# A change to a kernel

A Trainium2 kernel in Tile. Each change is traced through the code before it is run; then its result is given, and at the end why.

## The inputs

From the reference program:

~~~python
D_MODEL = 1024
BATCH = 1
SEQ = 512
DEPTH = 2
N_MIXERS = 2
EPS = 1e-6
ATTN_HEADS = 16
ATTN_KV_HEADS = 4
ATTN_HEAD_DIM = D_MODEL // ATTN_HEADS
ATTN_GROUP = ATTN_HEADS // ATTN_KV_HEADS
WINDOW = 128
BLOCK = 128
ROPE_THETA = 500000.0
ROPE_DIM = ATTN_HEAD_DIM // 4
Q_W = ATTN_HEADS * ATTN_HEAD_DIM
KV_W = ATTN_KV_HEADS * ATTN_HEAD_DIM
MEM_LEN = 256
MEM_HEADS = 4
MEM_HEAD_DIM = 128
MEM_W = MEM_HEADS * MEM_HEAD_DIM
LRU_WIDTH = D_MODEL
LRU_BLOCKS = 8
LRU_BLOCK_DIM = LRU_WIDTH // LRU_BLOCKS
LRU_C = 8.0
CONV_WIDTH = 4
CONV_LEFT = (CONV_WIDTH - 1) // 2
ATTN_IN_W = Q_W + 2 * KV_W + MEM_W
LRU_IN_W = 2 * LRU_WIDTH + MEM_W
MIX_OUT_W = Q_W + MEM_W
D_FF = 4 * D_MODEL
NEG = -1e30
kernel_name = "hybrid_window_gqa_rglru_memxattn_encoder"
_drawn_inputs = setup_inputs
def setup_inputs(seed: int = 0) -> dict:
    key = jax.random.key(seed)
    ks = jax.random.split(key, 24)
    n_attn = (DEPTH + N_MIXERS - 1) // N_MIXERS
    n_lru = DEPTH // N_MIXERS
    f32 = jnp.float32
    def nrm(k, shape, scale):
        return jax.random.normal(k, shape, f32) * scale
    u = jax.random.uniform(ks[20], (n_lru, 2, LRU_WIDTH), f32, minval=0.9, maxval=0.999)
    s = u ** (1.0 / LRU_C)
    lam = jnp.log(s) - jnp.log1p(-s)
    positions = (jnp.arange(SEQ, dtype=jnp.int32)[None, :]
                 + jax.random.randint(ks[21], (BATCH, 1), 0, 1024, dtype=jnp.int32))
    return {
        "x": nrm(ks[0], (BATCH, SEQ, D_MODEL), 1.0),
        "mem": nrm(ks[1], (BATCH, MEM_LEN, D_MODEL), 1.0),
        "positions": positions,
        "mix_norm": 1.0 + nrm(ks[2], (DEPTH, D_MODEL), 0.05),
        "mlp_norm": 1.0 + nrm(ks[3], (DEPTH, D_MODEL), 0.05),
        "mem_norm": 1.0 + nrm(ks[4], (D_MODEL,), 0.05),
        "final_norm": 1.0 + nrm(ks[5], (D_MODEL,), 0.05),
        "w_mem_kv": nrm(ks[6], (DEPTH, D_MODEL, 2 * MEM_W), D_MODEL ** -0.5),
        "w_out": nrm(ks[7], (DEPTH, MIX_OUT_W, D_MODEL), MIX_OUT_W ** -0.5),
        "w_up": nrm(ks[8], (DEPTH, D_MODEL, D_FF), D_MODEL ** -0.5),
        "w_down": nrm(ks[9], (DEPTH, D_FF, D_MODEL), D_FF ** -0.5),
        "attn_w_in": nrm(ks[10], (n_attn, D_MODEL, ATTN_IN_W), D_MODEL ** -0.5),
        "attn_sinks": nrm(ks[11], (n_attn, ATTN_HEADS), 0.5),
        "lru_w_in": nrm(ks[12], (n_lru, D_MODEL, LRU_IN_W), D_MODEL ** -0.5),
        "lru_conv_w": nrm(ks[13], (n_lru, CONV_WIDTH, LRU_WIDTH), CONV_WIDTH ** -0.5),
        "lru_conv_b": nrm(ks[14], (n_lru, LRU_WIDTH), 0.02),
        "lru_wa": nrm(ks[15], (n_lru, 2, LRU_BLOCKS, LRU_BLOCK_DIM, LRU_BLOCK_DIM), LRU_BLOCK_DIM ** -0.5),
        "lru_ba": nrm(ks[16], (n_lru, 2, LRU_WIDTH), 0.02),
        "lru_wx": nrm(ks[17], (n_lru, 2, LRU_BLOCKS, LRU_BLOCK_DIM, LRU_BLOCK_DIM), LRU_BLOCK_DIM ** -0.5),
        "lru_bx": nrm(ks[18], (n_lru, 2, LRU_WIDTH), 0.02),
        "lru_lambda": lam,
    }
def setup_inputs(seed=0):
    import zlib
    import numpy as np
    out = dict(_drawn_inputs(seed))
    spreads = {}
    factors = {'mem_norm': 8.0,
     'attn_sinks': 24.929,
     'lru_ba': 64.0,
     'lru_bx': 61.561,
     'lru_conv_b': 3.362}
    for name, (base, spread) in spreads.items():
        noise = np.random.default_rng([zlib.crc32(name.encode()), seed]).standard_normal(out[name].shape)
        drawn = base * np.exp(spread * noise) if base else spread * noise
        out[name] = __import__('jax').numpy.asarray(drawn.astype(out[name].dtype))
    for name, factor in factors.items():
        out[name] = (out[name] * factor).astype(out[name].dtype)
    return out
~~~

## The kernel

This version passes the check below. Parts that the changes do not touch are left out, as marked.

~~~python
from contextlib import ExitStack
import numpy as np
import concourse.bass as bass
import concourse.tile as tile
from concourse import mybir
from concourse._compat import with_exitstack
F32 = mybir.dt.float32
F32R = mybir.dt.float32r
I32 = mybir.dt.int32
AF = mybir.ActivationFunctionType
ALU = mybir.AluOpType
AX = mybir.AxisListType.X
PSUM = bass.MemoryType.PSUM
EPS = 1e-6
NEG = -1e30
S = 512
M = 256
D = 1024
KD = D // 128
NT = S // 128
MAGIC = 12582912.0
TWO_PI = 2.0 * np.pi
PI_BELOW = 3.141592
N_WTS = 208
C_MIX, C_MLP, C_MEM, C_FIN = 0, 16, 32, 40
C_CW, C_CB, C_BA, C_BX, C_LAM = 48, 80, 88, 104, 120
C_FREQ, C_SIGN, C_HPI, C_END = 136, 137, 138, 139
AHEAD_W = 250
AHEAD_E = 300
AHEAD_R = 60
AHEAD_T = 60
RAWS = 10
FIN_AT = 5
PRODUCTS = (1, 6, 7, 5, 3, 2, 4)
def two_pi_parts():
    parts, rest = [], TWO_PI
    for _ in range(3):
        e = np.floor(np.log2(rest)) - 6
        p = np.floor(rest / 2.0 ** e) * 2.0 ** e
        parts.append(float(p))
        rest -= p
    parts.append(float(np.float32(rest)))
    return parts
@with_exitstack
def trunk(ctx: ExitStack, tc, xT_d, memT_d, wts_d, cols_d, ident_d, mask_d, pos_d, sink_d, outT_d, out_d, order):
    nc = tc.nc
    V, A, T = nc.vector, nc.scalar, nc.tensor
    const = ctx.enter_context(tc.tile_pool(name="const", bufs=1))
    wp = ctx.enter_context(tc.tile_pool(name="wp", bufs=3))
    P = nc.gpsimd
    st = ctx.enter_context(tc.tile_pool(name="st", bufs=2))
    ps_m = ctx.enter_context(tc.tile_pool(name="ps_m", bufs=3, space=PSUM))
    ps_a = ctx.enter_context(tc.tile_pool(name="ps_a", bufs=2, space=PSUM))
    cols = const.tile([128, C_END], F32, name="cols")
    ident = const.tile([128, 128], F32, name="ident")
    ones = const.tile([128, 128], F32, name="ones")
    mask = const.tile([128, 384], F32, name="mask")
    sink = const.tile([128, 16], F32, name="sink")
    nsink = const.tile([128, 16], F32, name="nsink")
    m_bc = const.tile([128, M], F32, name="m_bc")
    m_col = const.tile([128, 2], F32, name="m_col")
    xall = const.tile([128, KD, S], F32, name="xT")
    xT = [xall[:, c] for c in range(KD)]
    def ahead(n):
        return tc.high_priority(offset=n)
    def col(i):
        return cols[:, i:i + 1]
    fetched = []
    def load_w(*key):
        if fetched:
            return split_w(*fetched.pop(0), key)
        return split_w(*fetch_w(), key)
    def fetch_w(pool=None):
        raw = (pool or wp).tile([128, 1024], F32, tag="raw", name="raw")
        nc.sync.dma_start(out=raw, in_=wts_d[fetch_n[0]])
        fetch_n[0] += 1
        return (raw,)
    fetch_n = [0]
    def split_w(raw, key):
        order.append(key)
        h = wp.tile([128, 1024], F32R, tag="wh", name="wh")
        l = wp.tile([128, 1024], F32R, tag="wl", name="wl")
        with ahead(AHEAD_W):
            A.copy(out=h, in_=raw)
            V.tensor_tensor(out=l, in0=raw, in1=h.bitcast(F32), op=ALU.subtract)
        return h, l
    def mm3(out, lhsT, rhs, start, stop):
        T.matmul(out, lhsT=lhsT[0], rhs=rhs[0], start=start, stop=False)
        T.matmul(out, lhsT=lhsT[0], rhs=rhs[1], start=False, stop=False)
        T.matmul(out, lhsT=lhsT[1], rhs=rhs[0], start=False, stop=stop)
    def part(pair, *idx):
        return (pair[(slice(None), 0) + idx], pair[(slice(None), 1) + idx])
    def wcol(w, i, n=128):
        return (w[0][:, i * n:(i + 1) * n], w[1][:, i * n:(i + 1) * n])
    def tok(t):
        return slice(t * 128, (t + 1) * 128)
    def mtile(n=S, name="mm"):
        return ps_m.tile([128, n], F32, tag="mm", name=name)
    def split(dst, src):
        A.copy(out=dst[0], in_=src)
        V.tensor_tensor(out=dst[1], in0=src, in1=dst[0].bitcast(F32), op=ALU.subtract)
    def split_scaled(dst, src, g):
        A.activation(out=dst[0], in_=src, func=AF.Copy, scale=g)
        V.scalar_tensor_tensor(out=dst[1], in0=src, scalar=g, in1=dst[0].bitcast(F32),
                               op0=ALU.mult, op1=ALU.subtract)
    def add_square(acc, src, first):
        if first:
            A.activation(out=acc, in_=src, func=AF.Square)
        else:
            sq = st.tile([128, S], F32, tag="sq", name="sq")[:, :src.shape[-1]]
            A.activation(out=sq, in_=src, func=AF.Square)
            V.tensor_tensor(out=acc, in0=acc, in1=sq, op=ALU.add)
    def rstd_of(acc, n, bc, pool=None):
        with ahead(AHEAD_R):
            r = rstd_cols([acc], n)
            nt = n // 128
            dg = (pool or st).tile([128, 4, 128], F32, tag="dg" if pool else "sq", name="dg")
            for t in range(nt):
                V.tensor_scalar(out=dg[:, t, :], in0=ident, scalar1=r[:, t:t + 1], scalar2=None, op0=ALU.mult)
            pb = ps_a.tile([128, S], F32, tag="pv", name="ps_bc", bufs=1)
            T.matmul(pb[:, :n], lhsT=ones, rhs=dg[:, :nt, :].rearrange("p t c -> p (t c)"), start=True, stop=True)
            A.copy(out=bc, in_=pb[:, :n])
        return r
    def rstd_cols(accs, n):
        nt = n // 128
        ps = ps_a.tile([128, S], F32, tag="pv", name="ps_ss", bufs=1)
        for t in range(nt):
            for i, acc in enumerate(accs):
                T.matmul(ps[:, t:t + 1], lhsT=acc[:, tok(t)], rhs=ones[:, 0:1], start=i == 0, stop=i == len(accs) - 1)
        v = st.tile([128, 4], F32, tag="v", name="v")[:, :nt]
        q = st.tile([128, 4], F32, tag="q", name="q")[:, :nt]
        r = st.tile([128, 4], F32, tag="r", name="r")[:, :nt]
        V.tensor_scalar(out=v, in0=ps[:, :nt], scalar1=1.0 / D, scalar2=EPS, op0=ALU.mult, op1=ALU.add)
        A.activation(out=q, in_=v, func=AF.Sqrt)
        V.reciprocal(out=r, in_=q)
        V.scalar_tensor_tensor(out=q, in0=r, scalar=-0.5, in1=r, op0=ALU.mult, op1=ALU.mult)
        V.tensor_tensor(out=q, in0=q, in1=v, op=ALU.mult)
        V.scalar_tensor_tensor(out=r, in0=q, scalar=1.5, in1=r, op0=ALU.add, op1=ALU.mult)
        return r
    def norm_in(pool, gcol):
        h = []
        acc = st.tile([128, S], F32, tag="acc", name="acc", bufs=1)
        for c in range(KD):
            t = pool.tile([128, 2, S], F32R, tag="h", name="h", bufs=KD)
            split_scaled(part(t), xT[c], col(gcol + c))
            add_square(acc, xT[c], c == 0)
            h.append(t)
        bc = st.tile([128, S], F32, tag="bc", name="bc", bufs=1)
        return h, rstd_of(acc, S, bc), bc
    def norm_full(pool, gcol):
        acc = st.tile([128, S], F32, tag="acc", name="acc", bufs=1)
        for c in range(KD):
            add_square(acc, xT[c], c == 0)
        bc = st.tile([128, S], F32, tag="bc", name="bc", bufs=1)
        rstd_of(acc, S, bc)
        h = []
        for c in range(KD):
            x = st.tile([128, S], F32, tag="sq", name="xn")
            V.scalar_tensor_tensor(out=x, in0=xT[c], scalar=col(gcol + c), in1=bc, op0=ALU.mult, op1=ALU.mult)
            t = pool.tile([128, 2, S], F32R, tag="h", name="h", bufs=KD)
            split(part(t), x)
            h.append(t)
        return h
    def proj(w, h, name):
        ps = mtile(S, name)
        for k in range(KD):
            mm3(ps, wcol(w, k), part(h[k]), k == 0, k == KD - 1)
        return ps
    def add_x(c, ps, cut=slice(0, S)):
        with ahead(AHEAD_E):
            V.tensor_tensor(out=xT[c][:, cut], in0=xT[c][:, cut], in1=ps, op=ALU.add)
    def w_out_group(l, row, o):
        for n2 in range(4):
            w = load_w("o", f"w_out{l}", row, n2 * 256)
            for n in range(2):
                ps = mtile(S, "ps_o")
                for k in range(4):
                    mm3(ps, wcol(w, n * 4 + k), part(o[k]), k == 0, k == 3)
                add_x(n2 * 2 + n, ps)
    def load_mem(pool, bufs=KD):
        raws, hs = [], []
        for c in range(KD):
            raw = pool.tile([128, M], F32, tag="mraw", name="mraw", bufs=bufs)
            nc.sync.dma_start(out=raw, in_=memT_d[c])
            raws.append(raw)
        for c in range(KD):
            t = pool.tile([128, 2, M], F32R, tag="memH", name="memH", bufs=KD)
            split_scaled(part(t), raws[c], col(C_MEM + c))
            hs.append(t)
        return raws, hs
    def mkv_tiles(pool):
        return ([pool.tile([128, 2, M], F32R, tag="mkh", name="mkh", bufs=4) for _ in range(4)],
                [pool.tile([128, 2, S], F32R, tag="mvh", name="mvh", bufs=2) for _ in range(2)])
    def mem_kv(l, pool, memH, mkh, mvh, stats=None, after_load=lambda: None):
        for i in range(4):
            w = load_w("s", f"w_mem{l}", i * 128)
            after_load()
            ps = ps_a.tile([128, M], F32, tag=("sc", "pt")[i % 2], name="ps_mk")
            for k in range(KD):
                mm3(ps, wcol(w, k), part(memH[k]), k == 0, k == KD - 1)
            if i == 0 and stats:
                stats()
            t = pool.tile([128, M], F32, tag="mkf", name="mkf", bufs=2)
            with ahead(AHEAD_E):
                V.tensor_tensor(out=t, in0=ps, in1=m_bc, op=ALU.mult)
            split(part(mkh[i]), t)
        for i in range(2):
            ps = [mtile(256, "ps_mv") for _ in range(2)]
            for half in range(2):
                w = load_w("m", f"w_mem{l}", half * 512, 512 + i * 256)
                after_load()
                for t in range(2):
                    for k in range(4):
                        mm3(ps[t], part(memH[half * 4 + k], tok(t)), wcol(w, k, 256), half == 0 and k == 0,
                            half == 1 and k == 3)
            for t in range(2):
                with ahead(AHEAD_E):
                    split_scaled(part(mvh[t], slice(i * 256, (i + 1) * 256)), ps[t], m_col[:, t:t + 1])
    def mem_attn(pool, w_in, col0, mkh, mvh, h, bc, o, bufs=2):
        for hd in range(4):
            ps = proj(load_w("s", w_in, col0 + hd * 128), h, "ps_mq")
            q = pool.tile([128, 2, S], F32R, tag="mq", name="mq", bufs=2)
            if bc is None:
                split_scaled(part(q), ps, 128.0 ** -0.5)
            else:
                qf = pool.tile([128, S], F32, tag="mqf", name="mqf", bufs=2)
                V.scalar_tensor_tensor(out=qf, in0=ps, scalar=128.0 ** -0.5, in1=bc, op0=ALU.mult, op1=ALU.mult)
                split(part(q), qf)
            p = pool.tile([128, NT, M], F32, tag="mp", name="mp", bufs=2)
            nm = pool.tile([128, NT], F32, tag="mnm", name="mnm", bufs=2)
            sm = pool.tile([128, NT], F32, tag="msm", name="msm", bufs=2)
            for g in range(2):
                sc = ps_a.tile([128, 2, M], F32, tag="sc", name="sc")
                for t2 in range(2):
                    mm3(sc[:, t2, :], part(q, tok(g * 2 + t2)), part(mkh[hd]), True, True)
                V.tensor_reduce(out=nm[:, g * 2:g * 2 + 2], in_=sc, axis=AX, op=ALU.max, negate=True)
                for t2 in range(2):
                    t = g * 2 + t2
                    A.activation(out=p[:, t, :], in_=sc[:, t2, :], func=AF.Exp, bias=nm[:, t:t + 1], scale=1.0,
                                 accum_out=sm[:, t:t + 1])
            V.reciprocal(out=sm, in_=sm)
            for t in range(NT):
                A.activation(out=p[:, t, :], in_=p[:, t, :], func=AF.Copy, scale=sm[:, t:t + 1])
            op = ps_a.tile([128, S], F32, tag="pv", name="pv", bufs=1)
            for m in range(2):
                pt = ps_a.tile([128, S], F32, tag="pt", name="pt")
                for t in range(NT):
                    T.transpose(pt[:, tok(t)], p[:, t, tok(m)], ident)
                ptr = pool.tile([128, 2, S], F32R, tag="mpt", name="mpt", bufs=2)
                split(part(ptr), pt)
                mm3(op, part(mvh[m], tok(hd)), part(ptr), m == 0, m == 1)
            split(part(o[hd]), op)
    class Quad:
        def __init__(self, pool, mat, k0, n0, first=False):
            self.a, self.pool, self.first = {}, pool, first
            self.key = ("q", mat, k0, n0)
        def raw(self, i, j):
            if (i, j) not in self.a:
                t = fetch_w(None if self.first or (i, j) == (0, 1) else self.pool)[0]
                order.append(self.key + (i, j))
                self.a[i, j] = t
            return self.a[i, j]
        def operand(self, i):
            a = self.raw
            if i == 1:
                a(0, 0), a(1, 0), a(1, 1)
                op = split_raw(a(0, 0))
                with ahead(AHEAD_W):
                    P.tensor_tensor(out=a(0, 0), in0=a(0, 0), in1=a(1, 0), op=ALU.add)
                    self.n = self.pool.tile([128, 1024], F32, tag="raw", name="wsum")
                    P.tensor_tensor(out=self.n, in0=a(0, 0), in1=a(1, 1), op=ALU.add)
            elif i == 6:
                op = split_raw(self.n)
                a(0, 1)
                with ahead(AHEAD_W):
                    P.tensor_tensor(out=a(1, 0), in0=a(1, 0), in1=a(1, 1), op=ALU.add)
            elif i == 7:
                op = split_raw(a(0, 0))
            elif i == 5:
                op = split_raw(a(1, 0))
                with ahead(AHEAD_W):
                    P.tensor_tensor(out=self.n, in0=self.n, in1=a(0, 1), op=ALU.add)
            else:
                op = split_raw({3: self.n, 2: a(0, 1), 4: a(1, 1)}[i])
            return op
    def split_raw(raw):
        h = wp.tile([128, 1024], F32R, tag="wh", name="wh")
        l = wp.tile([128, 1024], F32R, tag="wl", name="wl")
        with ahead(AHEAD_W):
            A.copy(out=h, in_=raw)
            V.tensor_tensor(out=l, in0=raw, in1=h.bitcast(F32), op=ALU.subtract)
        return h, l
    def blocks_of(pool):
        return {n: pool.tile([128, 4, 256], F32, tag=f"b{n}", name=f"b{n}", bufs=1) for n in (11, 12, 21, 22, 0)}
    def activations(pool, tag, b, bufs):
        def factor(i, fine=False):
            t = pool.tile([128, 2, 4, 256], F32R, tag=tag, name=tag, bufs=bufs)
            src = b[{1: 11, 6: 0, 7: 12, 5: 11, 3: 22, 2: 21, 4: 0}[i]]
            with ahead(AHEAD_T):
                if i == 4:
                    V.tensor_tensor(out=b[0], in0=b[0], in1=b[21], op=ALU.subtract)
                for k in (((0, 2), (2, 4)) if i == 1 else ((0, 4),)):
                    k = slice(*k)
                    h, l, x = t[:, 0, k], t[:, 1, k], src[:, k]
                    if i == 6:
                        A.activation(out=h, in_=x, func=AF.Copy, scale=-1.0)
                        V.scalar_tensor_tensor(out=l, in0=x, scalar=-1.0, in1=h.bitcast(F32), op0=ALU.mult,
                                               op1=ALU.subtract)
                    else:
                        split((h, l), x)
                if i == 1:
                    V.tensor_tensor(out=b[11], in0=b[11], in1=b[12], op=ALU.subtract)
                    V.tensor_tensor(out=b[0], in0=b[22], in1=b[11], op=ALU.add)
                    V.tensor_tensor(out=b[12], in0=b[22], in1=b[12], op=ALU.subtract)
            return t
        return factor
    def seven(quads, factor, taken):
        x, y, z = {}, {}, {}
        for i in PRODUCTS:
            t = factor(i)
            for q, w in enumerate(quads):
                wh, wl = w.operand(i)
                if i in (1, 2, 7):
                    {1: x, 2: y, 7: z}[i][q] = seven_bank()
                bank = (x if i in (1, 6, 5, 3) else y if i == 2 else z)[q]
                for p in range(2):
                    out = bank[:, p * 256:(p + 1) * 256]
                    for k in range(4):
                        c = slice((p * 4 + k) * 128, (p * 4 + k + 1) * 128)
                        first, last = i in (1, 2, 7) and p == 0 and k == 0, p == 1 and k == 3
                        T.matmul(out, lhsT=wh[:, c], rhs=t[:, 0, k], start=first, stop=False,
                                 skip_group_check=True)
                        T.matmul(out, lhsT=wh[:, c], rhs=t[:, 1, k], start=False, stop=False,
                                 skip_group_check=True)
                        T.matmul(out, lhsT=wl[:, c], rhs=t[:, 0, k], start=False, stop=last,
                                 skip_group_check=True)
                with ahead(AHEAD_E):
                    taken(q, i, bank.rearrange("p (a t) -> p a t", a=2))
    n_bank = [0]
    def seven_bank():
        n_bank[0] += 1
        if n_bank[0] % 5 < 3:
            return mtile(S, "ps_7")
        return ps_a.tile([128, S], F32, tag=("sc", "pt")[n_bank[0] % 2], name="ps_7")
    HALVES = (slice(0, 256), slice(256, 512))
    def mlp(l, extra=None):
        hpm = tc.tile_pool(name=f"hm{l}", bufs=7, side="right")
        hm = hpm.__enter__()
        with tc.tile_pool(name=f"raws{l}", bufs=RAWS) as rp, tc.tile_pool(name=f"mlp{l}", bufs=2) as up:
            b = blocks_of(up)
            acc = st.tile([128, S], F32, tag="acc", name="acc", bufs=1)
            for c in range(KD):
                for t in range(2):
                    A.activation(out=b[(11, 12, 21, 22)[c % 2 * 2 + t]][:, c // 2], in_=xT[c][:, HALVES[t]],
                                 func=AF.Copy, scale=col(C_MLP + 8 * l + c))
                add_square(acc, xT[c], c == 0)
            bc = st.tile([128, S], F32, tag="bc", name="bc", bufs=1)
            make = activations(hm, "h7", b, 7)
            h = {}
            def h_of(i):
                if i not in h:
                    h[i] = make(i)
                    if i == 1:
                        rstd_of(acc, S, bc)
                return h[i]
            def emit_up(g):
                if g == 0:
                    for i in PRODUCTS:
                        h_of(i)
                b.update(blocks_of(up))
                def taken(q, i, bank):
                    k = slice(q * 2, q * 2 + 2)
                    if i in (1, 6):
                        A.copy(out=b[{1: 11, 6: 21}[i]][:, k], in_=bank)
                    elif i == 5:
                        A.copy(out=b[22][:, k], in_=bank)
                        finish(22, k, zs[q], True)
                    elif i == 7:
                        zs[q] = bank
                    else:
                        finish({3: 12, 2: 11, 4: 21}[i], k, bank, i != 3)
                def finish(n, k, bank, more):
                    u = b[n][:, k]
                    if more:
                        V.tensor_tensor(out=u, in0=bank, in1=u, op=ALU.add)
                        bank = u
                    half = bc[:, HALVES[n % 10 - 1]].rearrange("p (o t) -> p o t", o=1).to_broadcast([128, 2, 256])
                    V.scalar_tensor_tensor(out=u, in0=bank, scalar=0.0, in1=half,
                                           op0=ALU.max if n < 20 else ALU.min, op1=ALU.mult)
                    A.activation(out=u, in_=u, func=AF.Square)
                zs = {}
                seven([Quad(rp, f"w_up{l}", 0, g * 8 + q * 4, g + q == 0) for q in range(2)], h_of, taken)
            def emit_down(g):
                def taken(q, i, bank):
                    if i == 7:
                        zs[q] = bank
                    for n in {1: (11,), 6: (21,), 7: (), 5: (22, 220), 3: (12,), 2: (11,), 4: (21,)}[i]:
                        src = bank
                        if n == 220:
                            n, src = 22, zs[q]
                        i0 = q * 4 + n // 10 - 1
                        dst = xall[:, i0:i0 + 3:2, HALVES[n % 10 - 1]]
                        V.tensor_tensor(out=dst, in0=dst, in1=src, op=ALU.add if n < 20 else ALU.subtract)
                zs = {}
                seven([Quad(rp, f"w_down{l}", g * 1024, q * 4) for q in range(2)],
                      activations(up, "u7", b, 2), taken)
            def emit_last():
                with tc.tile_pool(name="last", bufs=4, side="right") as lp:
                    u = {}
                    for n in (11, 21, 12, 22):
                        u[n] = lp.tile([128, 2, 4, 256], F32R, tag="ul", name="ul")
                        for k in range(2):
                            k = slice(2 * k, 2 * k + 2)
                            split((u[n][:, 0, k], u[n][:, 1, k]), b[n][:, k])
                    def down(w, half):
                        ps = mtile(256, "ps_d")
                        for k in range(KD):
                            mm3(ps, wcol(w, k), part(u[(11, 21)[k % 2] + half], k // 2), k == 0, k == KD - 1)
                        return ps
                    acc = st.tile([128, S], F32, tag="acc", name="acc", bufs=1)
                    for c in range(5):
                        w = load_w("s", f"w_down{l}", c * 128, 3 * 1024)
                        for half in range(2):
                            add_x(c, down(w, half), HALVES[half])
                        add_square(acc, xT[c], c == 0)
                    w = [load_w("s", f"w_down{l}", c * 128, 3 * 1024) for c in (5, 6, 7)]
                    for half in range(2):
                        cut = HALVES[half]
                        for c in (5, 6, 7):
                            add_x(c, down(w[c - 5], half), cut)
                            if half == 0 or c < 7:
                                add_square(acc[:, cut], xT[c][:, cut], False)
                        if half == 0:
                            final_first(acc, lp)
                    final_rest(acc, lp)
            for g in range(4):
                emit_up(g)
# ... lines 438 to 441 left out
                if g == 3 and l == 1:
                    emit_last()
                else:
                    emit_down(g)
    def final_first(acc, pool):
        cut = slice(0, 256)
        bc = pool.tile([128, 256], F32, tag="bcf", name="bcf")
        rstd_of(acc[:, cut], 256, bc, pool)
        for c in range(KD):
            V.scalar_tensor_tensor(out=xT[c][:, cut], in0=xT[c][:, cut], scalar=col(C_FIN + c), in1=bc,
                                   op0=ALU.mult, op1=ALU.mult)
            nc.sync.dma_start(out=outT_d[c], in_=xT[c][:, cut])
    def final_rest(acc, pool):
        cut = slice(256, S)
        sq = pool.tile([128, 256], F32, tag="bcf", name="sq7")
        A.activation(out=sq, in_=xT[7][:, cut], func=AF.Square)
        turned = [ps_a.tile([128, S], F32, tag=t, name="ps_out") for t in ("sc", "pt", "sc", "pt")]
        r = None
        for c in range(KD):
            A.activation(out=xT[c][:, cut], in_=xT[c][:, cut], func=AF.Copy, scale=col(C_FIN + c))
            if c == FIN_AT:
                r = rstd_cols([acc[:, cut], sq], 256)
            for t in range(2):
                T.transpose(turned[t * 2 + c // 4][:, tok(c % 4)], xT[c][:, tok(2 + t)], ident)
        for i in range(4):
            t, d = i // 2, i % 2
            o = pool.tile([128, S], F32, tag="fo", name="fo", bufs=4)
            if d == 0:
                A.activation(out=o, in_=turned[i], func=AF.Copy, scale=r[:, t:t + 1])
            else:
                V.tensor_scalar(out=o, in0=turned[i], scalar1=r[:, t:t + 1], scalar2=None, op0=ALU.mult)
            (nc.scalar if d == 0 else nc.sync).dma_start(out=out_d[tok(t), d * S:(d + 1) * S], in_=o)
    nc.gpsimd.memset(ones, 1.0)
    warm = const.tile([128, 1], F32, name="warm")
    A.activation(out=warm, in_=ones[:, 0:1], func=AF.Sqrt)
    nc.sync.dma_start(out=cols, in_=cols_d)
    nc.scalar.dma_start(out=ident, in_=ident_d)
    h_pool = tc.tile_pool(name="hp0", bufs=KD)
    hp = h_pool.__enter__()
    rope_pool = tc.tile_pool(name="ropet", bufs=2)
    rpt = rope_pool.__enter__()
    mkv_pool = tc.tile_pool(name="mkv0", bufs=1)
    kv0 = mkv_pool.__enter__()
    at_a = tc.tile_pool(name="at_a", bufs=1, side="right")
    ap = at_a.__enter__()
    mkh, mvh = mkv_tiles(kv0)
    with tc.tile_pool(name="memp", bufs=1) as mp:
        fetched.append(fetch_w())
        raws, memH = load_mem(mp)
        fetched.extend([fetch_w(), fetch_w()])
        x_left = list(range(KD))
        def load_x():
            if x_left:
                c = x_left.pop(0)
                nc.sync.dma_start(out=xT[c], in_=xT_d[c])
        def mem_stats():
            macc = mp.tile([128, M], F32, tag="macc", name="macc")
            for c in range(KD):
                add_square(macc, raws[c], c == 0)
            V.tensor_copy(out=m_col, in_=rstd_of(macc, M, m_bc))
        mem_kv(0, mp, memH, mkh, mvh, mem_stats, load_x)
    h, rcol, bc = norm_in(hp, C_MIX)
    om = ap.tile([128, 4, 2, S], F32R, tag="om", name="om")
    o_mem = [om[:, j] for j in range(4)]
    ma_pool = tc.tile_pool(name="ma0", bufs=2)
    mem_attn(ma_pool.__enter__(), "attn_in", 1536, mkh, mvh, h, bc, o_mem)
    nc.scalar.dma_start(out=mask, in_=mask_d)
    nc.scalar.dma_start(out=sink, in_=sink_d.partition_broadcast(128))
    V.tensor_scalar(out=nsink, in0=sink, scalar1=-1.0, scalar2=None, op0=ALU.mult)
    ck = rpt.tile([128, S], F32, name="ck", bufs=1)
    sk = rpt.tile([128, S], F32, name="sk", bufs=1)
    with tc.tile_pool(name="rope", bufs=1) as rp:
        posi = rp.tile([128, S], I32, name="posi")
        nc.sync.dma_start(out=posi, in_=pos_d.partition_broadcast(128))
        ang = rp.tile([128, S], F32, name="ang")
        kk = rp.tile([128, S], F32, name="kk")
        V.tensor_copy(out=ang, in_=posi)
        V.tensor_scalar(out=ang, in0=ang, scalar1=col(C_FREQ), scalar2=None, op0=ALU.mult)
        for unit in (4096.0, 1.0):
            V.tensor_scalar(out=kk, in0=ang, scalar1=1.0 / (TWO_PI * unit), scalar2=MAGIC, op0=ALU.mult, op1=ALU.add)
            V.tensor_scalar(out=kk, in0=kk, scalar1=-MAGIC, scalar2=None, op0=ALU.add)
            for p in two_pi_parts():
                V.scalar_tensor_tensor(out=ang, in0=kk, scalar=-p * unit, in1=ang, op0=ALU.mult, op1=ALU.add)
        V.tensor_scalar(out=ang, in0=ang, scalar1=PI_BELOW, scalar2=-PI_BELOW, op0=ALU.min, op1=ALU.max)
        A.activation(out=sk, in_=ang, func=AF.Sin)
        A.activation(out=ck, in_=ang, func=AF.Abs)
        A.activation(out=ck, in_=ck, func=AF.Sin, scale=-1.0, bias=col(C_HPI))
    V.scalar_tensor_tensor(out=sk, in0=sk, scalar=col(C_SIGN), in1=bc, op0=ALU.mult, op1=ALU.mult)
    V.tensor_tensor(out=ck, in0=ck, in1=bc, op=ALU.mult)
    HALF = (slice(0, 64), slice(64, 128))
    swap = [i ^ 8 for i in range(32)]
    ka, vv, qq = {}, {}, {}
    for g in range(2):
        for ab in range(2):
            ka[g, ab] = ap.tile([128, 2, S], F32R, tag="k", name="k", bufs=4)
    for t in range(NT):
        vv[t] = ap.tile([128, 2, 2, 192], F32R, tag="v", name="v", bufs=NT)
        nc.gpsimd.memset(vv[t][:, :, :, 64:128].bitcast(F32), 0.0)
    def rope(ps):
        t = rpt.tile([128, S], F32, tag="rt", name="rt")
        sh = rpt.tile([128, S], F32, tag="rs", name="rs")
        with ahead(AHEAD_E):
            V.tensor_tensor(out=t, in0=ps, in1=ck, op=ALU.mult)
            V.stream_shuffle(out=sh, in_=ps, mask=swap)
        V.tensor_tensor(out=sh, in0=sh, in1=sk, op=ALU.mult)
        V.tensor_tensor(out=t, in0=t, in1=sh, op=ALU.add)
        return t
    for g in range(2):
        t = rope(proj(load_w("s", "attn_in", 1024 + g * 128), h, "ps_k"))
        for ab in range(2):
            k, s = ka[g, ab], HALF[ab]
            for to in HALF:
                A.copy(out=k[to, 0], in_=t[s])
            for to in HALF:
                V.tensor_tensor(out=k[to, 1], in0=t[s], in1=k[s, 0].bitcast(F32), op=ALU.subtract)
    wv = [load_w("m", "attn_in", half * 512, 1280) for half in range(2)]
    for t in range(NT):
        ps = mtile(256, "ps_v")
        for k in range(KD):
            mm3(ps, part(h[k], tok(t)), wcol(wv[k // 4], k % 4, 256), k == 0, k == KD - 1)
        src = ps.rearrange("p (g a e) -> p g a e", g=2, a=2)
        for g in range(2):
            dst = [vv[t][:, i, g, :].rearrange("p (a e) -> p a e", a=3)[:, 0:3:2, :] for i in range(2)]
            with ahead(AHEAD_E):
                split_scaled(dst, src[:, g], rcol[:, t:t + 1])
    ma_pool.__exit__(None, None, None)
    mkv_pool.__exit__(None, None, None)
    at_b = tc.tile_pool(name="at_b", bufs=1, side="right")
    qp = at_b.__enter__()
    for g in range(2):
        for j in range(4):
            t = rope(proj(load_w("s", "attn_in", (g * 4 + j) * 128), h, "ps_q"))
            qq[g, j] = qp.tile([128, 2, S], F32R, tag="q", name="q", bufs=8)
            for ab in range(2):
                s, q = HALF[ab], qq[g, j][:, ab]
                A.copy(out=q[s], in_=t[s])
                V.tensor_tensor(out=q[HALF[1 - ab]], in0=t[s], in1=q[s].bitcast(F32), op=ALU.subtract)
    rope_pool.__exit__(None, None, None)
    h_pool.__exit__(None, None, None)
    def win_attn(g, pool, o):
        for n in range(NT):
            k0, k1 = max(0, n - 1), min(NT, n + 2)
            nk = (k1 - k0) * 128
            m0 = (k0 - n + 1) * 128
            op = ps_a.tile([128, S], F32, tag="pv", name="pv", bufs=1)
            for ab in range(2):
                p = pool.tile([128, 4, 384], F32, tag="p", name="p", bufs=3)
                nm = pool.tile([128, 4], F32, tag="nm", name="nm", bufs=3)
                sm = pool.tile([128, 4], F32, tag="sm", name="sm", bufs=3)
                dn = pool.tile([128, 4], F32, tag="dn", name="dn", bufs=3)
                c0 = g * 8 + ab * 4
                for j in range(4):
                    sc = ps_a.tile([128, S], F32, tag="sc", name="sc")[:, :nk]
# ... lines 595 to 597 left out
                    V.tensor_tensor_reduce(out=p[:, j, :nk], in0=sc, in1=mask[:, m0:m0 + nk],
                                           scale=-0.125, scalar=nsink[:, c0 + j:c0 + j + 1], op0=ALU.add, op1=ALU.min,
                                           accum_out=nm[:, j:j + 1])
                    A.activation(out=p[:, j, :nk], in_=p[:, j, :nk], func=AF.Exp, bias=nm[:, j:j + 1], scale=-1.0,
                                 accum_out=sm[:, j:j + 1])
                V.tensor_tensor(out=dn, in0=sink[:, c0:c0 + 4], in1=nm, op=ALU.add)
                A.activation(out=dn, in_=dn, func=AF.Exp)
                V.tensor_tensor(out=sm, in0=sm, in1=dn, op=ALU.add)
                V.reciprocal(out=sm, in_=sm)
                for j in range(4):
                    if ab:
                        A.activation(out=p[:, j, :nk], in_=p[:, j, :nk], func=AF.Copy, scale=sm[:, j:j + 1])
                    else:
                        V.tensor_scalar(out=p[:, j, :nk], in0=p[:, j, :nk], scalar1=sm[:, j:j + 1], scalar2=None,
                                        op0=ALU.mult)
                for kb in range(k0, k1):
                    pt = ps_a.tile([128, S], F32, tag="pt", name="pt")
                    for j in range(4):
                        T.transpose(pt[:, tok(j)], p[:, j, tok(kb - k0)], ident)
                    ptr = pool.tile([128, 2, S], F32R, tag="ptr", name="ptr", bufs=3)
# ... lines 618 to 622 left out
    at_c = tc.tile_pool(name="at_c", bufs=1, side="right")
    cp = at_c.__enter__()
    with tc.tile_pool(name="wa", bufs=2) as wa:
        o = [None, None]
        o[0] = cp.tile([128, 4, 2, S], F32R, name="o0")
        win_attn(0, wa, o[0])
        o[1] = cp.tile([128, 4, 2, S], F32R, name="o1")
# ... lines 630 to 636 left out
    mkv_pool = tc.tile_pool(name="mkv1", bufs=1, side="right")
    mem_pool = tc.tile_pool(name="memp1", bufs=1, side="right")
    mem1 = []
    def memory1():
        kv1 = mkv_pool.__enter__()
        mp = mem_pool.__enter__()
        mem1.extend([mkv_tiles(kv1), mp, load_mem(mp, 4)[1]])
    mlp(0, memory1)
    (mkh, mvh), mp, memH = mem1
    h_pool = tc.tile_pool(name="hp1", bufs=KD)
    hp = h_pool.__enter__()
    lo = tc.tile_pool(name="lo", bufs=KD)
# ... lines 649 to 652 left out
    o_mem = [lop.tile([128, 2, S], F32R, tag="o", name="om") for _ in range(4)]
    with tc.tile_pool(name="mem1", bufs=1) as m1:
        mem_attn(m1, "lru_in", 2048, mkh, mvh, h, None, o_mem)
    mkv_pool.__exit__(None, None, None)
    lr = tc.tile_pool(name="lr", bufs=2)
    lp = lr.__enter__()
    lam = cols[:, C_LAM:C_LAM + 16]
    sp4, sp8, ta, tb, te = [lp.tile([128, 16], F32, name=n, bufs=1) for n in ("sp4", "sp8", "ta", "tb", "te")]
    V.tensor_scalar(out=ta, in0=lam, scalar1=-1.0, scalar2=None, op0=ALU.mult)
    V.tensor_tensor(out=tb, in0=lam, in1=ta, op=ALU.min)
    A.activation(out=te, in_=tb, func=AF.Exp)
    V.tensor_scalar(out=tb, in0=te, scalar1=2.0, scalar2=None, op0=ALU.add)
    V.reciprocal(out=tb, in_=tb)
    V.tensor_tensor(out=te, in0=te, in1=tb, op=ALU.mult)
    V.tensor_tensor(out=tb, in0=te, in1=te, op=ALU.mult)
    V.memset(sp4, 1.0 / 19)
    for i in range(8, -1, -1):
        V.tensor_tensor(out=sp4, in0=sp4, in1=tb, op=ALU.mult)
        V.tensor_scalar(out=sp4, in0=sp4, scalar1=1.0 / (2 * i + 1), scalar2=None, op0=ALU.add)
    V.tensor_tensor(out=sp4, in0=sp4, in1=te, op=ALU.mult)
    V.tensor_scalar(out=sp4, in0=sp4, scalar1=2.0, scalar2=None, op0=ALU.mult)
    V.tensor_scalar(out=ta, in0=ta, scalar1=0.0, scalar2=None, op0=ALU.max)
    V.tensor_tensor(out=ta, in0=ta, in1=sp4, op=ALU.add)
    V.tensor_scalar(out=sp4, in0=ta, scalar1=4.0, scalar2=None, op0=ALU.mult)
    V.tensor_scalar(out=sp8, in0=ta, scalar1=-8.0, scalar2=None, op0=ALU.mult)
    rt, it, tt, xcs, xhs, hs, o_l = {}, {}, {}, {}, {}, {}, {}
    def xb_pair(c2):
        for c in (c2, c2 + 1):
            ps = proj(load_w("s", "lru_in", c * 128), h, "ps_xb")
            xc = xcs[c] = lp.tile([128, S], F32, tag="xc", name="xc", bufs=4)
# ... lines 683 to 689 left out
            xhs[c] = lp.tile([128, 2, S], F32R, tag="xh", name="xh", bufs=4)
            split(part(xhs[c]), xc)
    def lru_pair(c2):
        cs = (c2, c2 + 1)
        wg = load_w("g", c2)
        for e, c in enumerate(cs):
            rt[c] = lp.tile([128, 2, S], F32, tag="rt", name="rt", bufs=3)
            it[c] = lp.tile([128, 2, S], F32, tag="it", name="it", bufs=3)
            tt[c] = lp.tile([128, 2, S], F32, tag="tt", name="tt", bufs=3)
            for d in range(2):
                for b, (dst, bias) in enumerate(((rt[c], C_BA), (it[c], C_BX))):
                    pg = ps_a.tile([128, S], F32, tag=("sc", "pt")[b], name="ps_g")
# ... lines 702 to 713 left out
        for c in cs:
# ... lines 715 to 724 left out
            hs[c] = lp.tile([128, S], F32, tag="hs", name="hs", bufs=4)
            V.tensor_tensor(out=hs[c], in0=rt[c][:, 0, :], in1=rt[c][:, 1, :], op=ALU.add)
    def gate_pair(c2):
        for c in (c2, c2 + 1):
            ps = proj(load_w("s", "lru_in", 1024 + c * 128), h, "ps_gt")
            gl = lp.tile([128, S], F32, tag="gl", name="gl")
            A.activation(out=gl, in_=ps, func=AF.Gelu_apprx_tanh)
            V.tensor_tensor(out=gl, in0=gl, in1=hs[c], op=ALU.mult)
            o_l[c] = lop.tile([128, 2, S], F32R, tag="o", name="ol")
            split(part(o_l[c]), gl)
# ... lines 735 to 766 left out
def pack_cols(mix_norm, mlp_norm, mem_norm, final_norm, conv_w, conv_b, ba, bx, lam):
    freq, sign, half_pi = np.zeros((3, 128), np.float32)
    inv = (500000.0 ** (-2.0 * np.arange(8) / 16)).astype(np.float32)
    half_pi[:] = np.pi / 2
    for p in range(128):
        if p % 64 < 16:
            freq[p] = inv[p % 8]
            sign[p] = -1.0 if p % 64 < 8 else 1.0
    rows = [a.reshape(-1, 128) for a in (mix_norm, mlp_norm, mem_norm, final_norm, conv_w, conv_b, ba, bx, lam)]
    return np.ascontiguousarray(np.concatenate(rows + [freq[None], sign[None], half_pi[None]], 0).T)
def kernel(x, mem, positions, mix_norm, mlp_norm, mem_norm, final_norm, w_mem_kv, w_out, w_up, w_down, attn_w_in,
# ... lines 778 to 804 left out
    args = [nc.dram_tensor(n, a.shape, mybir.dt.from_np(a.dtype), kind="ExternalInput").ap() for n, a in arrays.items()]
    outs = [nc.dram_tensor(n, sh, F32, kind="ExternalOutput").ap()
# ... lines 807 to 813 left out
    first, rest = r.results[0]["outT"], r.results[0]["out"]
    return np.concatenate([first.reshape(1024, 256).T, rest], 0)[None]
~~~

## The check

Each version is built for the chip and then run in the instruction-level simulator with its race detector on. The run must end, and the outputs must be finite and agree with the reference within bounds. A version can fail by a data race, a semaphore race, a deadlock, NaN or inf, wrong values, a read of memory that it has not written, or a refusal by the build. The simulator fills memory that was never written with NaN and refuses most reads of bytes that still belong to an earlier tile. Tile gives a tile its slot at its first write; tiles of one tag take their slots in the order in which the code first writes them, while other ready work may be reordered; a deadlock over slots is found when the kernel is built. The race detector takes semaphore waits and drains, with what follows from them, as order. Queue order serves between TensorE's matmuls and transposes, except in the row-tile case below; on another engine it does not order a compute instruction's write after an earlier compute instruction's read, whatever the distance. It also counts as data races, when nothing orders them, two engines on one PSUM bank and 32-partition quadrant, reads included; two matmuls from different row tiles of one tiling mode into one bank and quadrant; and two Pool instructions in which different Q7 cores both read or both write the same 16 partitions, the cores being counted from each operand's start partition. A wait on an engine's compute instruction covers its earlier compute instructions. Most reads of SBUF or PSUM bytes last written under another tensor's name are refused, padding included.

## Change 1, to the kernel above

~~~diff
--- before.py
+++ after.py
@@ -29,7 +29,7 @@
 AHEAD_E = 300
 AHEAD_R = 60
 AHEAD_T = 60
-RAWS = 10
+RAWS = 9
 FIN_AT = 5
 PRODUCTS = (1, 6, 7, 5, 3, 2, 4)
 def two_pi_parts():
@@ -46,7 +46,7 @@
     nc = tc.nc
     V, A, T = nc.vector, nc.scalar, nc.tensor
     const = ctx.enter_context(tc.tile_pool(name="const", bufs=1))
-    wp = ctx.enter_context(tc.tile_pool(name="wp", bufs=3))
+    wp = ctx.enter_context(tc.tile_pool(name="wp", bufs=4))
     P = nc.gpsimd
     st = ctx.enter_context(tc.tile_pool(name="st", bufs=2))
     ps_m = ctx.enter_context(tc.tile_pool(name="ps_m", bufs=3, space=PSUM))
@@ -71,7 +71,7 @@
             return split_w(*fetched.pop(0), key)
         return split_w(*fetch_w(), key)
     def fetch_w(pool=None):
-        raw = (pool or wp).tile([128, 1024], F32, tag="raw", name="raw")
+        raw = (pool or wp).tile([128, 1024], F32, tag="raw", name="raw", bufs=RAWS if pool else 2)
         nc.sync.dma_start(out=raw, in_=wts_d[fetch_n[0]])
         fetch_n[0] += 1
         return (raw,)
@@ -262,36 +262,37 @@
             return self.a[i, j]
         def operand(self, i):
             a = self.raw
-            if i == 1:
-                a(0, 0), a(1, 0), a(1, 1)
-                op = split_raw(a(0, 0))
-                with ahead(AHEAD_W):
-                    P.tensor_tensor(out=a(0, 0), in0=a(0, 0), in1=a(1, 0), op=ALU.add)
+            with ahead(AHEAD_W):
+                if i == 1:
+                    a(0, 0), a(1, 0), a(1, 1)
+                    op = split_raw(a(0, 0))
+                    V.tensor_tensor(out=a(0, 0), in0=a(0, 0), in1=a(1, 0), op=ALU.add)
                     self.n = self.pool.tile([128, 1024], F32, tag="raw", name="wsum")
-                    P.tensor_tensor(out=self.n, in0=a(0, 0), in1=a(1, 1), op=ALU.add)
-            elif i == 6:
-                op = split_raw(self.n)
-                a(0, 1)
-                with ahead(AHEAD_W):
-                    P.tensor_tensor(out=a(1, 0), in0=a(1, 0), in1=a(1, 1), op=ALU.add)
-            elif i == 7:
-                op = split_raw(a(0, 0))
-            elif i == 5:
-                op = split_raw(a(1, 0))
-                with ahead(AHEAD_W):
-                    P.tensor_tensor(out=self.n, in0=self.n, in1=a(0, 1), op=ALU.add)
-            else:
-                op = split_raw({3: self.n, 2: a(0, 1), 4: a(1, 1)}[i])
+                    V.tensor_tensor(out=self.n, in0=a(0, 0), in1=a(1, 1), op=ALU.add)
+                elif i == 6:
+                    op = split_raw(self.n)
+                    a(0, 1)
+                elif i == 7:
+                    op = split_raw(a(0, 0))
+                    V.tensor_tensor(out=a(1, 0), in0=a(1, 0), in1=a(1, 1), op=ALU.add)
+                elif i == 5:
+                    op = split_raw(a(1, 0))
+                    V.tensor_tensor(out=self.n, in0=self.n, in1=a(0, 1), op=ALU.add)
+                else:
+                    op = split_raw({3: self.n, 2: a(0, 1), 4: a(1, 1)}[i])
             return op
     def split_raw(raw):
         h = wp.tile([128, 1024], F32R, tag="wh", name="wh")
         l = wp.tile([128, 1024], F32R, tag="wl", name="wl")
-        with ahead(AHEAD_W):
-            A.copy(out=h, in_=raw)
-            V.tensor_tensor(out=l, in0=raw, in1=h.bitcast(F32), op=ALU.subtract)
+        A.copy(out=h, in_=raw)
+        V.tensor_tensor(out=l, in0=raw, in1=h.bitcast(F32), op=ALU.subtract)
         return h, l
     def blocks_of(pool):
-        return {n: pool.tile([128, 4, 256], F32, tag=f"b{n}", name=f"b{n}", bufs=1) for n in (11, 12, 21, 22, 0)}
+        b = {0: pool.tile([128, 4, 256], F32, tag="b0", name="b0", bufs=1)}
+        for j in (1, 2):
+            b[j] = pool.tile([128, 2, 4, 256], F32, tag=f"b{j}", name=f"b{j}", bufs=1)
+            b[j * 10 + 1], b[j * 10 + 2] = b[j][:, 0], b[j][:, 1]
+        return b
     def activations(pool, tag, b, bufs):
         def factor(i, fine=False):
             t = pool.tile([128, 2, 4, 256], F32R, tag=tag, name=tag, bufs=bufs)
@@ -350,18 +351,18 @@
             b = blocks_of(up)
             acc = st.tile([128, S], F32, tag="acc", name="acc", bufs=1)
             for c in range(KD):
-                for t in range(2):
-                    A.activation(out=b[(11, 12, 21, 22)[c % 2 * 2 + t]][:, c // 2], in_=xT[c][:, HALVES[t]],
-                                 func=AF.Copy, scale=col(C_MLP + 8 * l + c))
                 add_square(acc, xT[c], c == 0)
             bc = st.tile([128, S], F32, tag="bc", name="bc", bufs=1)
+            rstd_of(acc, S, bc)
+            for c in range(KD):
+                two = [a.rearrange("p (t s) -> p t s", t=2) for a in (xT[c], bc)]
+                V.scalar_tensor_tensor(out=b[c % 2 + 1][:, :, c // 2], in0=two[0], scalar=col(C_MLP + 8 * l + c),
+                                       in1=two[1], op0=ALU.mult, op1=ALU.mult)
             make = activations(hm, "h7", b, 7)
             h = {}
             def h_of(i):
                 if i not in h:
                     h[i] = make(i)
-                    if i == 1:
-                        rstd_of(acc, S, bc)
                 return h[i]
             def emit_up(g):
                 if g == 0:
@@ -384,9 +385,7 @@
                     if more:
                         V.tensor_tensor(out=u, in0=bank, in1=u, op=ALU.add)
                         bank = u
-                    half = bc[:, HALVES[n % 10 - 1]].rearrange("p (o t) -> p o t", o=1).to_broadcast([128, 2, 256])
-                    V.scalar_tensor_tensor(out=u, in0=bank, scalar=0.0, in1=half,
-                                           op0=ALU.max if n < 20 else ALU.min, op1=ALU.mult)
+                    A.activation(out=u, in_=bank, func=AF.Relu, scale=1.0 if n < 20 else -1.0)
                     A.activation(out=u, in_=u, func=AF.Square)
                 zs = {}
                 seven([Quad(rp, f"w_up{l}", 0, g * 8 + q * 4, g + q == 0) for q in range(2)], h_of, taken)
@@ -488,7 +487,7 @@
     with tc.tile_pool(name="memp", bufs=1) as mp:
         fetched.append(fetch_w())
         raws, memH = load_mem(mp)
-        fetched.extend([fetch_w(), fetch_w()])
+        fetched.append(fetch_w())
         x_left = list(range(KD))
         def load_x():
             if x_left:
~~~

### Trace

1. The diff in order.
 - `RAWS` 10 to 9: default depth of pool `raws{l}`.
 - `wp` default `bufs` 3 to 4: tags `wh` and `wl`, 4 KiB per slot.
 - `fetch_w`: tag `raw` gets `bufs=RAWS if pool else 2`. It is 9 in `rp` and 2 in `wp`.
 - `Quad.operand`: the sums go from Pool to Vector. The `a(1, 0) += a(1, 1)` sum moves from i == 6 to i == 7. All of it is under `ahead(AHEAD_W)`.
 - `split_raw`: loses its own `ahead`.
 - `blocks_of`: b11/b12 become halves of tile `b1`, b21/b22 halves of `b2`.
 - `mlp` head: `rstd_of` before the blocks are written, `bc` folded into them by `scalar_tensor_tensor`.
 - `h_of`: no longer calls `rstd_of`.
 - `finish`: `Relu` with scale 1 or -1 replaces max/min times `bc`.
 - Start: one extra `fetch_w` queued after `load_mem` instead of two.

2. Space, since `wp` grows. Before: 3 tags × 3 × 4096 = 36864. After: (2 + 4 + 4) × 4096 = 40960, so +4096 everywhere, and -4096 in `rp`, which leaves `mlp` level. The attention phase, with `ma0` and `rope` open:
 - const: 576 + 512 + 512 + 1536 + 64 + 64 + 1024 + 32 + 16384 + 32 = 20736.
 - st: 4096 + 192 + 2048 + 2048 = 8384; with wp the running total is 70080.
 - hp0 32768, ropet 12288, mkv0 16384: 131520.
 - at_a: om 16384, k 16384, v 12288: 176576.
 - ma0: 8192 + 4096 + 8192 + 8192 + 128 = 28800: 205376.
 - rope 6144: 211520.
 The Trainium skill's SBUF page gives 224 KiB less 16 KiB scratch, about 208 KiB. It fits by about 1,300.

3. The window phase: 70080 + at_a 45056 + at_b 32768 + at_c 32768 = 180672. The printed tags of `wa` add p 18432, ptr 12288 and about 288, giving 211680. That also fits. The LRU phase has left-out lines, and its total is not formed here.

4. `wp` tag `raw` with two slots in ordinary loads. In `load_w`, `split_w` reads `raw` twice (the copy and the subtract) and nothing else reads it. Each raw is released after its own split. At the start, `fetched.append(fetch_w())` twice holds two raws, exactly two slots; the third fetch happens in `load_w` once `fetched` is empty, after the first two splits are written. No earlier raw needs the later one. Closed: each split depends only on its own DMA and on `wh`/`wl` slots.

5. `wh`/`wl` with four slots: `wv` holds two pairs and `emit_last` holds three in `w = [load_w(...) for c in (5, 6, 7)]`. Both fit in four.

6. `Quad` in `rp`. For g = 0, q = 1 the pool tiles are a(0,0), a(1,0), a(1,1) and `wsum`, four. Quad q = 0 has `first` set, so only its `wsum` is in `rp`. In later groups two quads hold 8 of 9 slots at once, (0,1) being in `wp`. Does `self.pool.tile(..., tag="raw", name="wsum")` without `bufs` disagree with 9? The pool default is `RAWS` = 9. Equal.

7. `Quad` with `first`. `fetch_w(None if self.first or (i, j) == (0, 1) else self.pool)` gives `pool=None` for every raw of the quad at g + q == 0, hence `wp`, tag `raw`, 2 slots. `seven` starts at i = 1 with q = 0, whose operand runs `a(0, 0), a(1, 0), a(1, 1)`. Previously three slots held these three. Now:
 - a(0,0): takes slot 0, once the earlier raws have been split.
 - a(1,0): takes slot 1.
 - a(1,1): its DMA needs slot 0 or 1 free.
 Can either be freed first?

8. Accessors of a(0,0) in the code: `split_raw(a(0, 0))`; the sum a(0,0) + a(1,0) written into a(0,0); `out=self.n, in0=a(0, 0), in1=a(1, 1)`; and the split at i == 7. The third reads a(1,1), so it cannot run before a(1,1)'s DMA has landed. The tile's release comes after all its accessors, so slot 0 is not freed before a(1,1) is written.

9. Accessors of a(1,0): the first sum; `V.tensor_tensor(out=a(1, 0), in0=a(1, 0), in1=a(1, 1), op=ALU.add)` at i == 7; and the split at i == 5. The second again reads a(1,1). Slot 1 is not freed before a(1,1) is written either.

10. Could the code reach a(1,1) in another memory or skip it? `raw` stores each tile in `self.a` once, and `self.first` applies to all four indices. The next requests change nothing. Reordering by priority cannot help, because the reads of a(1,1) are true data dependencies. a(1,1)'s DMA waits for a release of a(0,0) or a(1,0), and each release waits for an instruction that reads a(1,1). The cycle closes on every schedule, in `mlp(0, ...)`, g = 0.

11. The left-out part of `mlp` stands after `emit_up(g)`, outside the `Quad` code, so it cannot add a slot.

12. The move to Vector. Three-operand fp32 adds on SBUF tiles, all starting at partition 0, are legal for Vector. The two sums at i == 1 write a(0,0) after `split_raw` read it; Tile's dependency tracking puts waits on that write-after-read. The `a(1, 0)` sum at i == 7 precedes its split at i == 5, since `PRODUCTS` puts 7 before 5. `self.n` at i == 5 follows its split at 6 and precedes its read at 3. Values agree.

13. Blocks. Channel c and half t formerly went to (11, 12, 21, 22)[c % 2 * 2 + t], index c // 2. Now c even goes to b[1] and odd to b[2], first free index t, then c // 2. For c = 0 the halves are b11 and b12 at 0; for c = 3, b21 and b22 at 1; for c = 7, b21 and b22 at 3. Same places. Output `b[..][:, :, c // 2]` is [128, 2, 256] and both inputs rearrange to that shape. `activations` reads `b[11]` and the rest only after these writes. `bc` is written by `rstd_of` first.

14. `finish`. Token scale is positive, so scaling by `bc` before the up product instead of after leaves relu then square unchanged. For n ≥ 20, Relu(-x) squared equals min(x, 0) squared. When `bank` is PSUM, ScalarE may read it; when `more`, it is SBUF. No fault.

15. Weighing. The sums of space that can be formed fit, and the moved arithmetic and block layout hold. The slot cycle of steps 7 to 10 is certain on every schedule and would be met when the kernel is built, before any value is computed. The forecast is a deadlock over `wp`'s two `raw` slots, with a(1,1) of the first quad never getting one.

Verdict before the run: it deadlocks (chance of passing: 3 in 100).

### Result

The version deadlocked.

~~~text
DeadlockException: Deadlock detected!
Tile raw_3000 (needed by I-3001, InstDMACopy from kernel.py::75) is waiting for a slot of tag 'raw' (without tag= or offset=, a tile's tag is its name) of pool 'wp' (bufs=2); all of that tag's slots are held by raw_2996, raw_2998.
If the tiles on a line above must be live at the same time, raise bufs= for their tag or give some of them another tag.
  line 808, in kernel: with tile.TileContext(nc) as tc:
~~~

## Trying a fix

Steps 7 to 10 found this fault: in pool 'wp' (bufs=2), raw_2996 and raw_2998 are a(0,0) and a(1,0) of the first quad, and raw_3000 is a(1,1). Sending those three raws to `rp` avoids a third `wp` slot, which the attention phase cannot hold.

~~~diff
--- before.py
+++ after.py
@@ -257,5 +257,5 @@
         def raw(self, i, j):
             if (i, j) not in self.a:
-                t = fetch_w(None if self.first or (i, j) == (0, 1) else self.pool)[0]
+                t = fetch_w(None if (i, j) == (0, 1) else self.pool)[0]
                 order.append(self.key + (i, j))
                 self.a[i, j] = t
~~~

The first pair of quads now holds three raws and one `wsum` each, 8 of the 9 `rp` slots, as later groups do. Only two (0,1) raws remain in `wp`, one slot each, and their splits at i == 2 need no later raw. No pool grows, so space is unchanged. The remaining risk is a fault behind this one, in the merged `b1`/`b2` tiles or in a left-out line; both look unlikely. Chance of passing: 88 in 100.

The patched version passed the check.

The run confirms that the slot deadlock is gone and that the build found space and the values agreed; nothing was run on a chip. The patch cures the fault. It gives up loading the first quad's a(0,0), a(1,0) and a(1,1) into `wp`, outside the pool `rp`; each of these loads now also waits for the last use of any earlier pool's tile on the bytes that it takes in `rp`. `self.first` and the argument `g + q == 0` are now unused and could be removed.

## Why change 1 failed

A slot returns to its tag only after the last accessor of the tile in it, and no priority moves an accessor ahead of data that it reads. So two tiles that each still await an accessor that reads a third cannot free a slot for that third. The accessors stand in the code; the release rule comes from how Tile handles slots.

The passing kernel has the same `self.first` line, but its `wp` gave `raw` three slots, enough for the three tiles that the operand for i == 1 requests.

On a chip. The build stops while the instructions are being ordered, so no program exists and nothing reaches a chip.

The trace in hindsight. Steps 7 to 9 decided the result, and they hold: three raws wanted at once, two slots, and an accessor of each holder that reads a(1,1). Step 12 has a slip: of the two sums at i == 1 only the first writes a(0,0); the second reads it and writes `self.n`. The message confirms the pool, the depth of 2 and two holders; the roles are inferred from the order of requests. Step 3 rests partly on left-out `win_attn` lines, and step 11 judges left-out lines of `mlp` by their place. The failed build settles nothing about values. The patched version's pass settles that the phases of steps 2 and 3 fit, though not their exact totals, and, in the simulator, that the arithmetic of steps 12 to 14 holds, since the repair alters only which pool a raw comes from.

To carry over. When a change lowers the slots of a tag, find every caller that falls into that pool by a condition, count the tiles it requests before one can be released, and check whether every holder still awaits some accessor, not necessarily its last, that depends directly or indirectly on the tile still waiting.
